# A change to a kernel

A Trainium2 kernel in raw Bass. Each change is traced through the code before it is run; then its result is given, and at the end why.

## The inputs

From the reference program:

~~~python
D_MODEL = 1024
BATCH = 1
SEQ = 256
DEPTH = 2
PLE_DIM = 256
HEAD_DIM = 64
SB_WIDTH = D_MODEL // 4
SB_HEADS = SB_WIDTH // HEAD_DIM
MLA_WIDTH = D_MODEL // 2
MLA_HEADS = MLA_WIDTH // HEAD_DIM
MLA_NOPE_DIM = 64
MLA_ROPE_DIM = 32
MLA_V_DIM = HEAD_DIM
MLA_Q_RANK = 384
MLA_KV_RANK = 256
CONV_WIDTH = D_MODEL // 4
CONV_K = 3
MIX_WIDTH = SB_WIDTH + MLA_WIDTH + CONV_WIDTH
IN_SIZES = (SB_WIDTH, SB_WIDTH, SB_WIDTH,
            MLA_Q_RANK, MLA_KV_RANK, MLA_ROPE_DIM,
            CONV_WIDTH, CONV_WIDTH, CONV_WIDTH)
IN_WIDTH = sum(IN_SIZES)
D_FF = 2816
Q_BLOCK = 128
ROPE_BASE = 10000.0
EPS = 1e-6
NEG_INF = -1e30
GRID_W = 64
CTX_LEN = 256
N_MIXERS = 4
ROPE_THETA = 10000.0
NORM_EPS = 1e-6
NEG_INF_2 = -1e30
DA_HEADS = D_MODEL // (2 * HEAD_DIM)
DA_V_DIM = 2 * HEAD_DIM
SWA_HEADS = D_MODEL // HEAD_DIM
SWA_KV_HEADS = 4
SWA_WINDOW = 128
GA_HEADS = D_MODEL // HEAD_DIM
GA_KV_HEADS = 4
NA_HEADS = D_MODEL // HEAD_DIM
NA_ROWS = 8
NA_COLS = 16
N_GROUPS = 4
def setup_inputs(seed=0):
    out = dict(first_inputs(seed))
    for name, value in second_inputs(seed + 1).items():
        if name != "x":
            out[name + "_2"] = value
    return out
def setup_inputs(seed=0):
    import zlib
    import numpy as np
    out = dict(_drawn_inputs(seed))
    spreads = {}
    factors = {'g_mla_q': 6.288,
     'g_mla_kv': 4.125,
     'g_ffn2_post': 2.867,
     'g_ple_pre': 3.799,
     'mod_b_2': 4.044,
     'norm1_g_2': 8.0,
     'norm2_g_2': 8.0,
     'a_lam_2': 5.555,
     'a_subln_g_2': 8.0,
     'b_sink_2': 8.0,
     'moe_router_g_b_2': 8.0,
     'moe_router_e_b_2': 8.0,
     'final_g_2': 2.887}
    for name, (base, spread) in spreads.items():
        noise = np.random.default_rng([zlib.crc32(name.encode()), seed]).standard_normal(out[name].shape)
        drawn = base * np.exp(spread * noise) if base else spread * noise
        out[name] = jnp.asarray(drawn.astype(out[name].dtype))
    for name, factor in factors.items():
        out[name] = (out[name] * factor).astype(out[name].dtype)
    return out
~~~

## The kernel

This version passes the check below. Parts that the changes do not touch are left out, as marked.

~~~python
from contextlib import ExitStack
import numpy as np
import concourse.bass as bass
from concourse import mybir
F32 = mybir.dt.float32
I32 = mybir.dt.int32
ALU = mybir.AluOpType
ACT = mybir.ActivationFunctionType
AX = mybir.AxisListType.X
ENG = mybir.EngineType
P = 128
D = 1024
KT = D // P
S = 256
# ... lines 15 to 20 left out
NE = 32
BLOCK = (32, 32)
LAM_INIT = 0.8 - 0.6
MAXROWS = 32 * NE + 2 * 2 * S
# ... lines 25 to 31 left out
    def up(self, *what):
        self.count[1] += self.each
        self.table[(self.name,) + what] = self.count[1]
        return self.sem, self.each
    def at(self, *what):
        return self.sem, self.known[(self.name,) + what] if self.known else 1
# ... lines 38 to 40 left out
    def last(self):
        return self.sem, self.n
SIGNALS = {
    "pe_setup": "setup_turned cols_turned", "pe_norm": "post_summed norm_summed", "pe_gate_up": "ffn_gu", "pe_down": "ffn_down",
    "pe_mod": "mod_product mod_turned", "pe_mixer": "mx_product mx_pe", "pe_ple": "ple_product ple_p_turned", "pe_tokens": "t_summed",
    "pe_project": "pr_tile pr_rot", "pe_values": "v_tile", "pe_attend": "sc_done tw_turned av_done", "pe_out": "o_turned out_tile",
# ... lines 47 to 53 left out
    "dve_tokens": "t_gain t_recip t_normed", "dve_project": "pr_cos pr_sin pr_out", "dve_values": "v_out_dve",
    "dve_attend": "sc_dve wt_dve tw_dve av_out_dve", "dve_out": "o_recip o_scaled out_added", "dve_router": "r_logits_out r_dve",
    "dve_moe": "moe_combined moe_added", "dve_rows": "xr_step", "dve_picked": "xs_step", "dve_final": "final_step",
    "pool_setup": "zeros_set upad_zero", "pool_squares": "squares conv_u", "pool_moe": "pool_ended", "pool_pairs": "xs_paired",
}
# ... lines 59 to 65 stand in the diff
def common_constants():
    sel = np.zeros((P, 2))
    for g in range(4):
        sel[32 * g, 0] = sel[32 * g + 1, 1] = 1
    return {"ident": np.eye(P), "ones": np.ones((P, P)), "sel": sel}
# ... lines 71 to 113 left out
    at, where = 0, {}
# ... lines 115 to 120 left out
class Kernel:
# ... lines 122 to 128 left out
        self.arena = stack.enter_context(nc.sbuf_tensor("arena", [P, ARENA], F32))
        self.ps = stack.enter_context(nc.psum_tensor("ps", [P, 8, BANK], F32))
# ... lines 131 to 150 left out
    def first_memory(self):
# ... lines 152 to 154 left out
        self.eps, self.zero = self.take(1), self.take(2)
        self.cols2 = self.take(2, P)
        self.mod = self.take(DEPTH * 48, 2)
# ... lines 158 to 194 left out
        self.ybuf = self.nc.dram_tensor("expert_out", [MAXROWS + 2 * P, D], F32).ap()
# ... lines 196 to 198 left out
        self.g1 = [C[:, l * KT:(l + 1) * KT] for l in range(DEPTH)]
        self.g2 = [C[:, (2 + l) * KT:(3 + l) * KT] for l in range(DEPTH)]
        self.gf, self.subln = C[:, 32:40], C[:, 56:57]
        a = self.a
        tmp = [t[:, 0, 0:P] for t in (self.cvb, self.cvc, self.cvh)]
        self.rows = [(self.rowst, [a[n].rearrange("l (k p) -> (l k) p", p=P) for n in GAINS]),
                     (tmp[0], [a["g_mla_q"].rearrange("l (k p) -> (l k) p", p=P), a["g_mla_kv"].rearrange("l (k p) -> (l k) p", p=P),
                               a["w_conv"].rearrange("l j (k p) -> (l j k) p", p=P)]),
                     (tmp[1], [a["norm1_g_2"].rearrange("l (k p) -> (l k) p", p=P), a["norm2_g_2"].rearrange("l (k p) -> (l k) p", p=P),
                               a["final_g_2"].rearrange("(k p) -> k p", p=P), a["c_2"].rearrange("o (k p) -> (o k) p", p=P),
                               a["c_ctx_2"].rearrange("(k p) -> k p", p=P), a["a_subln_g_2"]]),
# ... lines 210 to 215 left out
        self.slots2 = [self.take(4096) for _ in range(6)]
        self.const2 = self.constants("constants_const2", second_constants(), 1850)
        self.h2 = self.take(KT, 2 * S)
        self.Q, self.K, self.V = (self.take(KT, 2 * S) for _ in range(3))
        self.pad = self.arena[:, self.top:self.top + 4096]
        self.sqb = self.take(4, BANK)
        self.take(KT * S - 4 * BANK)
        self.rscale2 = self.take(S)
        self.pr2 = self.take(2, 2 * BANK)
        self.at = self.take(2, 4 * P)
        self.lnA = self.take(2, 2 * KT)
        self.st = self.take(4, 16)
        self.ss, self.sink = self.take(32), self.take(16)
# ... lines 229 to 231 left out
        self.Kflat = self.K.rearrange("p a b -> p (a b)")
# ... lines 233 to 239 left out
        at = (i * DEPTH + l) * KT
        return self.cols[:, at:at + KT]
    def gain_mla(self, l):
        at = P
        return self.cols[:, at + l * 3:at + l * 3 + 3], self.cols[:, at + 6 + l * 2:at + 6 + l * 2 + 2]
    def conv_w(self, l, i, j):
        at = P + 10 + (l * 3 + i) * 2 + j
        return self.cols[:, at:at + 1]
    def mod_col(self, l, which, k, s):
        at = l * 48 + which * 8 + k
        return self.mod[:, at, s:s + 1]
def sp_setup(k):
    sp, s, a = k.nc.sync, k.s, k.a
# ... lines 253 to 255 left out
    sp, s, a = k.nc.sync, k.s, k.a
# ... lines 257 to 261 left out
    for i, (dst, parts) in enumerate(k.rows):
# ... lines 263 to 306 left out
    V, s = k.nc.vector, k.s
# ... lines 308 to 320 left out
    V, s = k.nc.vector, k.s
# ... lines 322 to 325 left out
    V, s = k.nc.vector, k.s
    prod = k.cq[:, 1, 0:2 * 64].rearrange("p (a b) -> p a b", a=2)
    lv = k.lt.rearrange("p (a t) b -> p a t b", t=2)
    step = s["lam_step"]
# ... lines 330 to 341 left out
    V, s, t, R = k.nc.vector, k.s, k.rope_t, ROPE
    step = s["rope_step"]
# ... lines 344 to 389 left out
        last = pe.matmul(k.ps[:, 0, 0:S], k.c["ones"], k.sq[:, t, :], start=(t == 0), stop=(t == 7))
    last.then_inc(*s["post_summed"].up(l, name))
def dve_post_norm(k, l, name, y, gain):
    V, s, r = k.nc.vector, k.s, k.rscale[:, 0:S]
# ... lines 394 to 457 left out
    V, s, r = k.nc.vector, k.s, k.rscale[:, S:2 * S]
# ... lines 459 to 464 left out
    slot = (c + f) % 2
# ... lines 466 to 474 left out
    sp, s = k.nc.sync, k.s
# ... lines 476 to 480 left out
    sp, s = k.nc.sync, k.s
    wg, wu, wd = (k.a[n].rearrange("l (k p) f -> p (l k) f", p=P) for n in FFN_W[f])
    def gate_up(c):
        slot, g, u, _ = ffn_views(k, f, c)
# ... lines 485 to 487 left out
        slot, _, _, d = ffn_views(k, f, c)
# ... lines 489 to 512 left out
        slot, g, u, _ = ffn_views(k, f, T // 2)
# ... lines 514 to 527 left out
        slot, _, _, d = ffn_views(k, f, T // 2)
# ... lines 529 to 539 left out
        slot, g, u, _ = ffn_views(k, f, 0)
# ... lines 541 to 583 left out
        last = pe.matmul(k.ps[32 * g:32 * g + 32, bank, :], k.cs[:, t, :], k.mslots[slot][:, t, :], start=(t % 2 == 0), stop=(t % 2 == 1),
                         tile_position=(0, 32 * g), skip_group_check=True)
# ... lines 586 to 590 left out
        last = pe.matmul(k.ps[:, bank, at + 2 * q:at + 2 * q + 2], row[:, q * P:(q + 1) * P], k.c["sel"], start=True, stop=True, skip_group_check=True)
    last.then_inc(*s["mod_turned"].up(l, m))
def dve_modulation_out(k, l, m, bank, at):
    V, s = k.nc.vector, k.s
# ... lines 595 to 624 left out
    V, s = k.nc.vector, k.s
# ... lines 626 to 654 left out
SCORE_BANKS = (5, 0, 6, 4, 7, 1)
# ... lines 656 to 662 left out
def score_group(k, g):
    bank = SCORE_BANKS[g]
# ... lines 665 to 667 left out
def sp_mixer(k, l):
    sp, s, a = k.nc.sync, k.s, k.a
# ... lines 670 to 672 left out
        at, n = IN_AT[name]
# ... lines 674 to 698 left out
    rows = k.ybuf.rearrange("(n p) d -> p n d", p=P)
# ... lines 700 to 712 left out
    pe, s, c, ps, h = k.nc.tensor, k.s, k.c, k.ps, k.h
    done, on = s["mx_product"], s["mx_pe"]
# ... lines 715 to 724 left out
        for bank, name in enumerate(("q", "k")):
# ... lines 726 to 734 left out
        last = product("cq", j, k.banks(4, 2, S)[:, j, :], k.hu)
# ... lines 736 to 742 left out
        last = pe.matmul(ps[ROPE, 7, 0:S], w[:, t, 256:288], h[:, t, :], start=(t == 0), stop=(t == KT - 1), tile_position=(0, 64), skip_group_check=True)
# ... lines 744 to 746 left out
        last = pe.matmul(ps[:, 5, 0:S], c["ones"], k.sq[:, t, :], start=(t == 0), stop=(t == 2), skip_group_check=True)
# ... lines 748 to 753 left out
        last = pe.matmul(ps[:, 2 + hd % 2, (hd // 2) * P:(hd // 2 + 1) * P], k.sbk[r, hd // 2, P:S], k.sbq[r, hd // 2, P:S],
                         start=True, stop=True, skip_group_check=True)
# ... lines 756 to 758 left out
        last = pe.matmul(ps[:, 6, 0:S], c["ones"], k.sq[:, 3 + t, :], start=(t == 0), stop=(t == 1), skip_group_check=True)
# ... lines 760 to 833 left out
        at = 2 * (hd % 2) + hd // 2
        pe.matmul(ps[o, 3, (hd // 2) * S:(hd // 2 + 1) * S], k.sbv[:, 0, hd * 64:(hd + 1) * 64], az[:, at, 0:S], start=(hd // 2 == 0), stop=False, skip_group_check=True)
        last = pe.matmul(ps[o, 3, (hd // 2) * S + P:(hd // 2 + 1) * S], k.sbv[:, 1, hd * 64:(hd + 1) * 64], az[:, at, S:S + P],
                         start=False, stop=True, skip_group_check=True)
# ... lines 838 to 853 left out
        last = pe.matmul(ps[o, b, col + P:col + S], k.v[:, 1, hd * 64:(hd + 1) * 64], k.pt[:, hd, S:S + P], start=False, stop=True, skip_group_check=True)
# ... lines 855 to 868 left out
    act, s, ps = k.nc.scalar, k.s, k.ps
    up, on = s["mx_act"], s["mx_pe"]
# ... lines 871 to 890 left out
    act.activation(az, az, ACT.Exp, scale=-1.0).then_inc(*up.up())
    act.wait_ge(*up.last())
    act.activation(az, az, ACT.Ln, bias=1.0).then_inc(*up.up(l, "log"))
# ... lines 894 to 925 left out
def dve_mixer(k, l):
    V, s, c, ps = k.nc.vector, k.s, k.c, k.ps
    up, on = s["mx_dve"], s["mx_pe"]
# ... lines 929 to 982 left out
    scale = float((64 + 32) ** -0.5)
# ... lines 984 to 1028 left out
def sp_ple(k, l):
    sp, s, a = k.nc.sync, k.s, k.a
    wg = a["w_ple_gate"].rearrange("l (k p) f -> p (l k) f", p=P)
    wp = a["w_ple_proj"].rearrange("l (k p) f -> p (l k) f", p=P)
    rows = a["p"].rearrange("l a (t q) d -> q (l a t) d", q=P)
# ... lines 1034 to 1050 left out
    pe, s, ps = k.nc.tensor, k.s, k.ps
# ... lines 1052 to 1103 left out
    V, s = k.nc.vector, k.s
# ... lines 1105 to 1119 left out
def sp_chunk(k, n, slot, src, *before):
    sp, s = k.nc.sync, k.s
    for w in before:
        sp.wait_ge(*w)
    width = src.shape[1] * src.shape[2]
    dst = k.slots2[slot][:, 0:width].rearrange("p (a b) -> p a b", a=src.shape[1])
    sp.dma_start(dst, src).then_inc(*s[f"slot{slot}"].up("chunk", n))
def chunk_view(k, slot, width):
    return k.slots2[slot][:, 0:KT * width].rearrange("p (k f) -> p k f", k=KT)
def columns(w, at, n=512):
    return w.rearrange("(k p) f -> p k f", p=P)[:, :, at:at + n]
def pe_sums(k, tag, t, w):
    pe, s = k.nc.tensor, k.s
    pe.wait_ge(*s["t_squared"].at(tag, t))
    pe.matmul(k.ps[:, 7, 0:w], k.c["ones"], k.sqb[:, t % 4, 0:w], start=(t == 0), stop=(t == KT - 1), skip_group_check=True).then_inc(*s["t_summed"].up(tag, t))
def act_square(k, tag, t, w):
    act, s = k.nc.scalar, k.s
    if t >= 4:
        act.wait_ge(*s["t_summed"].at(tag, t - 4))
    act.activation(k.sqb[:, t % 4, 0:w], k.x[:, t, 0:w], ACT.Square).then_inc(*s["t_squared"].up(tag, t))
def act_modulated(k, tag, which, l, streams):
    act, s = k.nc.scalar, k.s
    r = k.at[:, 0, :]
    act.wait_ge(*s["t_summed"].at(tag, KT - 1))
    for st in streams:
        act.activation(r[:, st * S:(st + 1) * S], k.ps[:, 7, st * S:(st + 1) * S], ACT.Sqrt, scale=1.0 / D, bias=k.eps[:, 0:1]).then_inc(*s["t_root"].up(tag, st))
    for t in range(KT):
        for st in streams:
            H = k.h2[:, t, st * S:(st + 1) * S]
            act.wait_ge(*s["t_normed"].at(tag, t, st))
            act.activation(H, H, ACT.Identity, bias=k.mod_col(l, which, t, st)).then_inc(*s["t_made"].up(tag, t, st))
def dve_modulated(k, tag, which, l, streams):
    V, s = k.nc.vector, k.s
    gains = (k.g1 if which == 0 else k.g2)[l]
    r = k.at[:, 0, :]
    for st in streams:
        at = l * 48 + which * 8 + 8
        V.scalar_tensor_tensor(k.lnA[:, st, 0:KT], k.mod[:, at:at + 8, st], 1.0, gains, ALU.add, ALU.mult).then_inc(*s["t_gain"].up())
    V.wait_ge(*s["t_gain"].last())
    for st in streams:
        V.wait_ge(*s["t_root"].at(tag, st))
        V.reciprocal(r[:, st * S:(st + 1) * S], r[:, st * S:(st + 1) * S]).then_inc(*s["t_recip"].up())
    V.wait_ge(*s["t_recip"].last())
    for t in range(KT):
        for st in streams:
            c = slice(st * S, (st + 1) * S)
            V.scalar_tensor_tensor(k.h2[:, t, c], k.x[:, t, c], k.lnA[:, st, t:t + 1], r[:, c], ALU.mult, ALU.mult).then_inc(*s["t_normed"].up(tag, t, st))
def pe_project(k, tag, first, slots, ntok, tiles, dup=False, made=None, behind=None):
    pe, s = k.nc.tensor, k.s
    def rotate(j):
        pe.wait_ge(*s["pr_copied"].at(tag, j))
        if j >= 2:
            pe.wait_ge(*s["pr_sin"].at(tag, j - 2))
        elif behind:
            pe.wait_ge(*s["pr_sin"].at(behind, 6 + j))
        pe.matmul(k.ps[:, 4 + j % 2, 0:S], k.c["rotx"], k.pr2[:, j % 2, 0:S], start=True, stop=True, skip_group_check=True).then_inc(*s["pr_rot"].up(tag, j))
    n = tiles * 64 if dup else 512
    for j in range(tiles):
        slot = slots[j // 4]
        w = chunk_view(k, slot, n)
        if j % 4 == 0:
            pe.wait_ge(*s[f"slot{slot}"].at("chunk", first + j // 4))
        if j >= 4:
            pe.wait_ge(*s["pr_out"].at(tag, j - 4))
        elif behind:
            pe.wait_ge(*s["pr_out"].at(behind, 4 + j))
        halves = ((0, 64), (64, 64)) if dup else ((0, P),)
        for o, m in halves:
            c0 = j * 64 if dup else (j % 4) * P
            for t in range(KT):
                if made is not None and j == 0:
                    pe.wait_ge(*made[t])
                last = pe.matmul(k.ps[o:o + m, j % 4, 0:ntok], w[:, t, c0:c0 + m], k.h2[:, t, 0:ntok], start=(t == 0), stop=(t == KT - 1),
                                 tile_position=(0, o), skip_group_check=True)
        last.then_inc(*s["pr_tile"].up(tag, j))
        if j > 0:
# ... lines 1196 to 1222 stand in the diff
    for c in range(0, cols, 512):
        m = min(512, cols - c)
        slot = slots[c // 512]
        w = chunk_view(k, slot, m)
        pe.wait_ge(*s[f"slot{slot}"].at("chunk", first + c // 512))
# ... lines 1228 to 1234 left out
def act_values(k, tag, l, cols):
    act, s = k.nc.scalar, k.s
    for n in range(1, cols // min(512, cols) * 4, 2):
        m = min(512, cols)
        act.wait_ge(*s["v_tile"].at(tag, n))
        act.activation(k.vtok[l][:, n % 4, n // 4 * 512:n // 4 * 512 + m], k.ps[:, 6 + n % 2, 0:m], ACT.Copy).then_inc(*s["v_out_act"].up(tag, n))
# ... lines 1241 to 1358 left out
def dve_attend_b(k, items):
# ... lines 1360 to 1362 left out
    for n in range(N + 2):
        if n < N:
            st = k.st[:, n % 4, :]
            sink = k.sink[:, 2 * items[n][0]:2 * items[n][0] + 2]
# ... lines 1367 to 1446 left out
class Routing:
# ... lines 1448 to 1452 left out
    def choice_tiles(self):
        nt = self.nt
# ... lines 1455 to 1478 left out
    def step(self, name, g, i, per):
        return self.n[name].sem, g * per + i + 1
class Picked(Routing):
    def __init__(self, k, l):
# ... lines 1483 to 1499 left out
        self.yring = k.at.rearrange("p a b -> p (a b)")
# ... lines 1501 to 1507 stand in the diff
        self.numbers(l)
# ... lines 1509 to 1535 left out
def expert_slots(e):
    return ((2, 3, 4), (5, 0, 1), (6, 7, 9))[e % 3]
# ... lines 1538 to 1549 stand in the diff
    slot = (row_slots if l else expert_slots)(e)[i]
    w = k.a[f"moe_w_{name}_2"]
    if i < 2:
        src = w.rearrange("l e (p k) f -> p (l e) (k f)", p=P)[:, e + l * NE, :]
        dst = k.wslots[slot]
    else:
        q = P // BLOCK[l]
        src = w.rearrange("l e (q p j) d -> p (l e q) (j d)", q=q, p=P)[:, (e + l * NE) * q:(e + l * NE + 1) * q, :]
        dst = k.wslots[slot].rearrange("p (q d) -> p q d", q=q)
    sp.dma_start(dst, src).then_inc(*s[f"slot{slot}"].up("expert", l, e))
def sp_experts_rows(k, m, first):
    sp, s, l = k.nc.sync, k.s, m.l
    for p in range(3 * NE):
        sp.wait_ge(*(first[ROW_SLOTS[p]] if p < 10 else s["moe_ended"].at(l, "expert", (p - 10) // 3)))
        sp_expert_part(k, l, p // 3, p % 3)
def sp_experts(k, m, first):
    sp, s, l = k.nc.sync, k.s, m.l
    for e in range(NE):
        if e >= 3:
            sp.wait_ge(*s["moe_ended"].at(l, "expert", e - 3))
# ... lines 1570 to 1573 left out
def pe_count(k, m):
    pe, s, ps, c, l, nt = k.nc.tensor, k.s, k.ps, k.c, m.l, m.nt
# ... lines 1576 to 1584 left out
def dve_first_of(k, m, vals, n, mx, eq, oh):
    V, r, nt = k.nc.vector, k.s["r_dve"], m.nt
# ... lines 1587 to 1596 left out
def dve_choice(k, m):
    V, s, ps, c, l, nt, BL = k.nc.vector, k.s, k.ps, k.c, m.l, m.nt, m.BL
# ... lines 1599 to 1655 left out
def first_block(k, m, e, engine):
    nc, last = k.nc, MAXROWS // m.BL
    loaded = nc.values_load(m.ibase[0:1, e:e + 1], engines=(engine,), min_val=0, max_val=last, skip_runtime_bounds_check_because="sums of block counts")
    held = nc.alloc_registers(f"first_block{nc.next_id()}", engines=(engine,))
    nc.regs_alu(held, loaded, 0, op=ALU.max)
    return nc.snap(held, min_val=0, max_val=last)
# ... lines 1662 to 1752 left out
def act_project_picked(k, m):
# ... lines 1754 to 1775 left out
    act.activation(m.root.rearrange("p (t c) -> p t c", t=4)[:, :, 0], ps[:, 3, 144:148], ACT.Sqrt, scale=1.0 / D, bias=k.eps[:, 0:1]).then_inc(*s["xs_root"].up())
    act.activation(k.lnA[:, 0, KT:KT + 1], k.eps, ACT.Exp)
    act.wait_ge(*s["xs_turned"].at("root"))
    act.activation(m.rootT, ps[:, 1, 0:P], ACT.Copy).then_inc(*s["xs_row"].up())
def dve_project_picked(k, m):
    V, s = k.nc.vector, k.s
    for j in range(KT):
        V.wait_ge(*s["out_tile"].at(0, j))
        for st in range(2):
            X = k.x[:, j, st * S:(st + 1) * S]
# ... lines 1786 to 1789 left out
        if j == 1:
            V.wait_ge(*s["xs_prepared"].at("bias"))
            for st in range(2):
                last = V.tensor_tensor(m.bias2[:, st, :], k.ps[:, 3, 36 * st:36 * st + 36], m.bias, ALU.add)
            last.then_inc(*s["xs_step"].up("bias"))
def dve_picked_factors(k, m):
    V, s = k.nc.vector, k.s
# ... lines 1797 to 1803 stand in the diff
        V.tensor_tensor(m.shifts[:, st, :, :], k.c["ident"].unsqueeze(1).broadcast_to([P, KT, P]), shift.unsqueeze(2).broadcast_to([P, KT, P]), ALU.mult).then_inc(*r.up())
    V.wait_ge(*r.last())
    for st in range(2):
        V.tensor_reduce(m.wsum[:, 36 * st:36 * st + 36], m.wsh[:, st, :, :].rearrange("p k e -> p e k"), AX, ALU.add)
        V.tensor_tensor(m.wp[:, st, :, :], m.wr, m.gains[:, st, :].unsqueeze(2).broadcast_to([P, KT, 36]), ALU.mult)
    V.memset(m.root, 0.0)
    V.memset(m.zero, 0.0).then_inc(*r.up("factors"))
def act_router_picked(k, m):
# ... lines 1812 to 1814 left out
    for t, half in HALVES:
        act.wait_ge(*s["xs_shifted"].at(t, half))
        act.activation(permuted(m.rows[:, t, :], half), k.ps[:, HALF_BANKS[t, half], :].rearrange("p (j a b) -> p b j a", j=4, b=KT), ACT.Copy,
                       scale=m.r[:, t:t + 1]).then_inc(*s["xs_out"].up(t, half))
# ... lines 1819 to 1848 left out
def pe_experts_picked(k, m):
    pe, s, ps, l, BL, W, F = k.nc.tensor, k.s, k.ps, m.l, m.BL, m.W, m.F
# ... lines 1851 to 1856 left out
    for e in range(NE):
# ... lines 1858 to 1862 left out
        with pe.Fori(first_block(k, m, e, ENG.PE), first_block(k, m, e + 1, ENG.PE)) as g:
# ... lines 1864 to 1878 left out
            pe.wait_ge(*s[f"slot{sl[2]}"].at("expert", l, e))
            pe.wait_ge(*m.step("h_ready", g, 1, 1))
            pe.wait_ge(*m.step("y_ready", g, 0, 1))
# ... lines 1882 to 1886 left out
        pe.matmul(ps[0:32, 0, 511:512], k.c["ident"][:, 0:32], k.c["ident"][:, 0:1], start=True, stop=True, skip_group_check=True).then_inc(*s["moe_ended"].up(l, "expert", e))
def act_experts_picked(k, m):
    act, s, ps, l, BL, W = k.nc.scalar, k.s, k.ps, m.l, m.BL, m.W
    act.wait_ge(*s["r_dve"].at(l, "based"))
    act.wait_ge(*m.step("x_picked", 0, 1, 1))
    act.activation(m.xe, ps[:, 1, 0:256], ACT.Copy).then_inc(m.n["x_out"].sem, 1)
    for e in range(NE):
        with act.Fori(first_block(k, m, e, ENG.Activation), first_block(k, m, e + 1, ENG.Activation)) as g:
# ... lines 1895 to 1897 left out
            act.wait_ge(*m.step("x_picked", g, 2, 1))
            act.activation(m.xe, ps[:, 1, 0:256], ACT.Copy).then_inc(m.n["x_out"].sem, 1)
# ... lines 1900 to 1906 stand in the diff
    act.wait_ge(*m.step("y_out", g, 0, 64))
    for q in range(4):
        act.dma_start(k.ybuf[bass.ds(g * BL, BL), W * q:W * q + W], m.yring[BL * q:BL * q + BL, bass.ds(((g + 1) & 1) * W, W)]).then_inc(m.n["y_out"].sem, 16)
def dve_picked_turned(k, m, g):
    V = k.nc.vector
    V.wait_ge(*m.step("x_turned", g, 1, 1))
    V.tensor_copy(m.xeT.rearrange("p (h j) s -> p j h s", j=2), k.ps[:, 1, 256:512].rearrange("p (j h s) -> p j h s", j=2, h=4)).then_inc(m.n["x_ready"].sem, 1)
# ... lines 1914 to 1920 stand in the diff
    dve_weights(k, m)
    V.tensor_scalar(m.idest, m.dest, 32.0, None, ALU.add).then_inc(*r.up(l, "routed"))
    dve_picked_turned(k, m, 0)
    dve_places(k, m, 1)
    for e in range(NE):
        with V.Fori(first_block(k, m, e, ENG.DVE), first_block(k, m, e + 1, ENG.DVE)) as g:
# ... lines 1927 to 1934 left out
def pool_experts(k, m):
    pool, s, l = k.nc.gpsimd, k.s, m.l
# ... lines 1937 to 1977 stand in the diff
        slot = slots[j // 4]
        w = chunk_view(k, slot, 512)
        if j % 4 == 0:
            pe.wait_ge(*s[f"slot{slot}"].at("chunk", first + j // 4))
# ... lines 1982 to 2030 left out
def act_project_rows(k, m):
    act, s = k.nc.scalar, k.s
    act.activation(k.lnA[:, 0, KT:KT + 1], k.eps, ACT.Sqrt)
    for half in range(2):
        act.wait_ge(*s["xr_turned"].at(4 * half + 3))
        for t in range(2):
            if half or t:
                act.wait_ge(*s["xr_squared"].last())
            act.activation(m.junk, acc_bank(k, t, half), ACT.Square, accum_out=m.ss[:, t, half:half + 1]).then_inc(*s["xr_squared"].up(t, half))
        if half:
            act.wait_ge(*s["xr_step"].at("summed"))
            act.activation(m.r, m.r, ACT.Sqrt, scale=1.0 / D, bias=k.eps[:, 0:1]).then_inc(*s["xr_root"].up())
        for t in range(2):
            act.activation(token_rows(k, t, 2 * half, 2), acc_bank(k, t, half), ACT.Copy).then_inc(*s["xr_out"].up(t, half))
def dve_project_rows(k, m):
    V, s = k.nc.vector, k.s
    for j in range(KT):
        V.wait_ge(*s["out_tile"].at(1, j))
        X = k.x[:, j, 0:S]
        V.scalar_tensor_tensor(X, k.ps[:, j % 3, 0:S], k.mod_col(1, 2, j, 0), X, ALU.mult, ALU.add).then_inc(*s["out_added"].up(1, j))
# ... lines 2051 to 2054 left out
def dve_row_factors(k, m):
    V, s, c = k.nc.vector, k.s, m.c
# ... lines 2057 to 2064 stand in the diff
    V.wait_ge(*r.last())
    V.tensor_reduce(m.wsum, m.wsh.rearrange("p k e -> p e k"), AX, ALU.add).then_inc(*r.up())
    V.tensor_tensor(m.wp, m.wr, m.gain.unsqueeze(2).broadcast_to([P, KT, 36]), ALU.mult).then_inc(*r.up())
    V.tensor_tensor(m.stairs[:, 0, :].rearrange("p (a b) -> p a b", a=8), c["stair"].rearrange("p (a b) -> p a b", a=8),
                    m.gain.unsqueeze(2).broadcast_to([P, 8, 16]), ALU.mult).then_inc(*r.up())
    V.memset(m.zero, 0.0).then_inc(*r.up())
    V.tensor_tensor(m.gates, k.c["ident"].unsqueeze(1).broadcast_to([P, KT, P]), gate.unsqueeze(2).broadcast_to([P, KT, P]), ALU.mult).then_inc(*r.up("factors"))
def dve_row_factors_out(k, m):
# ... lines 2073 to 2075 left out
    V.tensor_tensor(m.bias2, k.ps[:, 3, 0:36], m.bias, ALU.add).then_inc(*r.up())
    V.tensor_copy(m.cols.rearrange("p i k -> p (i k)"), k.ps[:, 3, 64:80]).then_inc(*r.up())
    V.tensor_copy(m.gate5, k.ps[:, 3, 128:384]).then_inc(*r.up("factors_out"))
def act_router_rows(k, m):
    act, s, l = k.nc.scalar, k.s, m.l
    act.wait_ge(*s["r_logits"].at(l))
    act.dma_start(final_gain(k), k.a["final_g_2"].rearrange("(o u c) -> o u c", o=1, u=4).broadcast_to([P, 4, 256])).then_inc(*s["gain_in"].up())
# ... lines 2083 to 2088 left out
def dve_router_rows(k, m):
    V, s, ps, nt = k.nc.vector, k.s, k.ps, m.nt
# ... lines 2091 to 2105 left out
def pe_pick(k, m, bank=1):
    for t in range(2):
        for q in range(4):
            rows = token_rows(k, t, 0, 4).rearrange("p u (r v c) -> p v c u r", v=4, c=2)[:, q, :, :, :]
# ... lines 2110 to 2122 left out
def pe_experts_rows(k, m):
    pe, s, ps, l, BL, W, F = k.nc.tensor, k.s, k.ps, m.l, m.BL, m.W, m.F
# ... lines 2125 to 2169 left out
    total = first_block(k, m, NE, ENG.PE)
# ... lines 2171 to 2213 left out
def dve_turned(k, m, g):
    V = k.nc.vector
    gain, shift = (m.cols[:, i, :].rearrange("p (h j) -> p j h", j=2).unsqueeze(3).broadcast_to([P, 2, 4, 32]) for i in range(2))
    X = m.xeT.rearrange("p (h j) s -> p j h s", j=2)
# ... lines 2218 to 2276 left out
def sp_program(k, ms, out):
# ... lines 2278 to 2286 left out
    sp.wait_ge(*s["zeroed"].at(1, D // 2))
# ... lines 2288 to 2290 left out
    for n in range(6):
        sp_chunk(k, n, n, columns(w, 512 * n))
    w = a["a_w_o_2"][0]
    sp_chunk(k, 6, 0, columns(w, 0), s["pr_tile"].at("q0", 3))
    sp_chunk(k, 7, 1, columns(w, 512), s["pr_tile"].at("q0", 7))
    sp_experts(k, ms[0], {2: s["pr_tile"].at("k0", 3), 3: s["pr_tile"].at("k0", 7), 4: s["v_tile"].at("v0", 3), 5: s["v_tile"].at("v0", 7),
                          0: s["out_tile"].at(0, 3), 1: s["out_tile"].at(0, 7), 6: s["xs_shifted"].at(*HALVES[-1]), 7: s["xs_shifted"].at(*HALVES[-1]), 9: s["out_tile"].at(0, 7)})
    w = a["b_w_qkv_2"][0]
# ... lines 2299 to 2308 stand in the diff
    sp_final(k, out)
def pe_program(k, ms):
# ... lines 2311 to 2323 left out
    pe.wait_ge(*s["pr_out"].at("k0", 7))
# ... lines 2325 to 2327 left out
    pe_attention_a_end(k)
    pe.wait_ge(*s["o_out"].at(7))
# ... lines 2330 to 2340 stand in the diff
    pe.wait_ge(*s["v_out_act"].at("v1", 3))
    pe_attend(k, 1, items_b())
    pe.wait_ge(*s["av_out_act"].at(1, 15))
    pe_project_rows(k, ms[1], 12, (0, 1), k.h2)
# ... lines 2345 to 2347 left out
def act_program(k, ms):
# ... lines 2349 to 2362 left out
    act.wait_ge(*s["zeroed"].at(1, D // 2))
    act.activation(k.lnA[:, 0, KT:KT + 1], k.eps, ACT.Sqrt)
    for t in range(KT):
        act_square(k, "a0", t, 2 * S)
    act_modulated(k, "a0", 0, 0, (0, 1))
    act_project(k, "q0", k.Q, 2 * S, 8)
    act_project(k, "k0", k.K, 2 * S, 8, behind="q0")
# ... lines 2370 to 2390 stand in the diff
    act_project_rows(k, ms[1])
    act_router_rows(k, ms[1])
    act_experts_rows(k, ms[1])
    act_final(k)
def dve_program(k, ms):
# ... lines 2396 to 2403 left out
    V.wait_ge(*s["zeroed"].at(1, D // 2))
    dve_modulated(k, "a0", 0, 0, (0, 1))
    V.wait_ge(*s["const2"].at())
    dve_project(k, "q0", k.Q, 2 * S, 8)
    dve_project(k, "k0", k.K, 2 * S, 8)
    dve_values(k, "v0", 0, D)
    dve_attend_a(k, items_a())
    dve_attention_a_end(k)
# ... lines 2412 to 2421 stand in the diff
    dve_attend_b(k, items_b())
# ... lines 2423 to 2466 left out
~~~

## The check

Each version is built for the chip and then run in the instruction-level simulator with its race detector on. The run must end, and the outputs must be finite and agree with the reference within bounds. A version can fail by a data race, a semaphore race, a deadlock, NaN or inf, wrong values, a read of memory that it has not written, or a refusal by the build. The simulator fills memory that was never written with NaN and refuses most reads of bytes that still belong to an earlier tile. The race detector takes semaphore waits and drains, with what follows from them, as order. Queue order serves between TensorE's matmuls and transposes, except in the row-tile case below; on another engine it does not order a compute instruction's write after an earlier compute instruction's read, whatever the distance. It also counts as data races, when nothing orders them, two engines on one PSUM bank and 32-partition quadrant, reads included; two matmuls from different row tiles of one tiling mode into one bank and quadrant; and two Pool instructions in which different Q7 cores both read or both write the same 16 partitions, the cores being counted from each operand's start partition. A wait on an engine's compute instruction covers its earlier compute instructions. Most reads of SBUF or PSUM bytes last written under another tensor's name are refused, padding included.

## Change 1, to the kernel above

~~~diff
--- before.py
+++ after.py
@@ -59,7 +59,7 @@
 LOADS = """
 const0 const1 const2 pos_in x_in ctx_in rows0 rows1 rows2 rows3 lam_in
 arrive0 arrive1 arrive2 arrive3 arrive_uq arrive_ukv p_in mod_in0 mod_in1 zeroed
-slot0 slot1 slot2 slot3 slot4 slot5 slot6 slot7 slot8 slot9 const3 gain_in sink_in router_in gathered0 gathered1 gathered2 gathered3 stored
+slot0 slot1 slot2 slot3 slot4 slot5 slot6 slot7 slot8 slot9 const30 const31 gain_in sink_in router_in0 router_in1 gathered0 gathered1 gathered2 gathered3 stored stored_last
 """.split()
 PICKED_BLOCKS = "picks x_picked x_out x_turned x_ready gated silu hidden h_turned h_ready down y_ready y_out".split()
 ROW_BLOCKS = "picks x_picked x_out x_turned x_ready gated silu hidden h_turned h_ready down y_ready puts puts_turned puts_out half_put".split()
@@ -1196,27 +1196,31 @@
             rotate(j - 1)
     rotate(tiles - 1)
 def act_project(k, tag, dst, ntok, tiles, behind=None):
+    for j in range(tiles):
+        act_project_tile(k, tag, dst, ntok, j, behind)
+def act_project_tile(k, tag, dst, ntok, j, behind=None):
     act, s = k.nc.scalar, k.s
+    act.wait_ge(*s["pr_tile"].at(tag, j))
+    if j >= 2:
+        act.wait_ge(*s["pr_out"].at(tag, j - 2))
+    elif behind:
+        act.wait_ge(*s["pr_out"].at(behind, 6 + j))
+    act.activation(k.pr2[:, j % 2, 0:S], k.ps[:, j % 4, 0:S], ACT.Copy).then_inc(*s["pr_copied"].up(tag, j))
+    if ntok > S:
+        act.activation(dst[:, j, S:2 * S], k.ps[:, j % 4, S:2 * S], ACT.Copy).then_inc(*s["pr_copied"].up(tag, j, "ctx"))
+def dve_project(k, tag, dst, ntok, tiles):
     for j in range(tiles):
-        act.wait_ge(*s["pr_tile"].at(tag, j))
-        if j >= 2:
-            act.wait_ge(*s["pr_out"].at(tag, j - 2))
-        elif behind:
-            act.wait_ge(*s["pr_out"].at(behind, 6 + j))
-        act.activation(k.pr2[:, j % 2, 0:S], k.ps[:, j % 4, 0:S], ACT.Copy).then_inc(*s["pr_copied"].up(tag, j))
-        if ntok > S:
-            act.activation(dst[:, j, S:2 * S], k.ps[:, j % 4, S:2 * S], ACT.Copy).then_inc(*s["pr_copied"].up(tag, j, "ctx"))
-def dve_project(k, tag, dst, ntok, tiles):
+        dve_project_tile(k, tag, dst, ntok, j)
+def dve_project_tile(k, tag, dst, ntok, j):
     V, s = k.nc.vector, k.s
-    for j in range(tiles):
-        tmp = k.pr2[:, j % 2, 0:S]
-        V.wait_ge(*(s["pr_copied"].at(tag, j, "ctx") if ntok > S else s["pr_copied"].at(tag, j)))
-        V.tensor_tensor(dst[:, j, 0:S], k.ps[:, j % 4, 0:S], k.c["cosx"], ALU.mult).then_inc(*s["pr_cos"].up(tag, j))
-        V.wait_ge(*s["pr_rot"].at(tag, j))
-        V.tensor_tensor(tmp, k.ps[:, 4 + j % 2, 0:S], k.c["sinx"], ALU.mult).then_inc(*s["pr_sin"].up(tag, j))
-        V.wait_ge(*s["pr_cos"].last())
-        V.wait_ge(*s["pr_sin"].last())
-        V.tensor_tensor(dst[:, j, 0:S], dst[:, j, 0:S], tmp, ALU.add).then_inc(*s["pr_out"].up(tag, j))
+    tmp = k.pr2[:, j % 2, 0:S]
+    V.wait_ge(*(s["pr_copied"].at(tag, j, "ctx") if ntok > S else s["pr_copied"].at(tag, j)))
+    V.tensor_tensor(dst[:, j, 0:S], k.ps[:, j % 4, 0:S], k.c["cosx"], ALU.mult).then_inc(*s["pr_cos"].up(tag, j))
+    V.wait_ge(*s["pr_rot"].at(tag, j))
+    V.tensor_tensor(tmp, k.ps[:, 4 + j % 2, 0:S], k.c["sinx"], ALU.mult).then_inc(*s["pr_sin"].up(tag, j))
+    V.wait_ge(*s["pr_cos"].last())
+    V.wait_ge(*s["pr_sin"].last())
+    V.tensor_tensor(dst[:, j, 0:S], dst[:, j, 0:S], tmp, ALU.add).then_inc(*s["pr_out"].up(tag, j))
 def pe_values(k, tag, first, slots, cols):
     pe, s = k.nc.tensor, k.s
     n = 0
@@ -1501,7 +1505,7 @@
         self.wsh = K[:, 3072:3648].rearrange("p (s k e) -> p s k e", s=2, k=KT)
         self.shift_rows = k.pad[:, 2048:4096].rearrange("p (s d) -> p s d", s=2)
         self.rows = k.hflat.rearrange("p (t d) -> p t d", t=4)
-        self.g2 = k.Kflat.rearrange("p (t d) -> p t d", t=4)
+        self.g1, self.g2 = k.slots2[0].rearrange("p (t d) -> p t d", t=4), k.Kflat.rearrange("p (t d) -> p t d", t=4)
         self.n = {n: Signal(k, f"picked_{n}", [k.stack.enter_context(k.nc.semaphore(f"picked_{n}")), 0]) for n in PICKED_BLOCKS}
 class Rows(Routing):
     def __init__(self, k, l):
@@ -1538,12 +1542,12 @@
 ROW_SLOTS = (2, 3, 4, 5, 7, 9, 6, 0, 1, 8)
 def row_slots(e):
     return [ROW_SLOTS[(3 * e + i) % 10] for i in range(3)]
-def act_router_load(k, m):
-    act, a, l, s = k.nc.scalar, k.a, m.l, k.s["router_in"]
-    act.dma_start(m.wr[:, :, 0:4], a["moe_router_g_2"][l].rearrange("(k p) e -> p k e", p=P)).then_inc(*s.up())
-    act.dma_start(m.wr[:, :, 4:36], a["moe_router_e_2"][l].rearrange("(k p) e -> p k e", p=P)).then_inc(*s.up())
-    act.dma_start(m.bias[:, 0:4], a["moe_router_g_b_2"][l:l + 1, :].broadcast_to([P, 4])).then_inc(*s.up())
-    act.dma_start(m.bias[:, 4:36], a["moe_router_e_b_2"][l:l + 1, :].broadcast_to([P, 32])).then_inc(*s.up(l))
+def router_load(k, queue, m):
+    a, l, s = k.a, m.l, k.s[f"router_in{m.l}"]
+    queue.dma_start(m.wr[:, :, 0:4], a["moe_router_g_2"][l].rearrange("(k p) e -> p k e", p=P)).then_inc(*s.up())
+    queue.dma_start(m.wr[:, :, 4:36], a["moe_router_e_2"][l].rearrange("(k p) e -> p k e", p=P)).then_inc(*s.up())
+    queue.dma_start(m.bias[:, 0:4], a["moe_router_g_b_2"][l:l + 1, :].broadcast_to([P, 4])).then_inc(*s.up())
+    queue.dma_start(m.bias[:, 4:36], a["moe_router_e_b_2"][l:l + 1, :].broadcast_to([P, 32])).then_inc(*s.up(l))
 def sp_expert_part(k, l, e, i):
     sp, s = k.nc.sync, k.s
     name = ("gate", "up", "down")[i]
@@ -1797,7 +1801,7 @@
     r = s["xs_step"]
     for st in range(2):
         V.scalar_tensor_tensor(m.gains[:, st, :], k.mod[:, 32:40, st], 1.0, k.g2[0], ALU.add, ALU.mult).then_inc(*r.up("gains"))
-    V.wait_ge(*s["router_in"].at(0))
+    V.wait_ge(*s["router_in0"].at(0))
     for st in range(2):
         shift = k.mod[:, 24:32, st]
         V.tensor_tensor(m.wsh[:, st, :, :], m.wr, shift.unsqueeze(2).broadcast_to([P, KT, 36]), ALU.mult)
@@ -1900,7 +1904,12 @@
             act_store_rows(k, m, g)
             act.wait_ge(*m.step("down", g, 1, 1))
             act.activation(m.yring[:, bass.ds((g & 1) * W, W)], ps[:, 3, 0:W], ACT.Copy).then_inc(m.n["y_ready"].sem, 1)
-    act_store_rows(k, m, first_block(k, m, NE, ENG.Activation))
+    act_store_last(k, m, first_block(k, m, NE, ENG.Activation))
+def act_store_last(k, m, g):
+    act, BL, W = k.nc.scalar, m.BL, m.W
+    act.wait_ge(*m.step("y_ready", g, 0, 1))
+    for q in range(4):
+        act.dma_start(k.ybuf[bass.ds(g * BL, BL), W * q:W * q + W], m.yring[BL * q:BL * q + BL, bass.ds(((g + 1) & 1) * W, W)]).then_inc(*k.s["stored_last"].up(q))
 def act_store_rows(k, m, g):
     act, BL, W = k.nc.scalar, m.BL, m.W
     act.wait_ge(*m.step("y_ready", g, 0, 1))
@@ -1914,7 +1923,7 @@
 def dve_experts_picked(k, m):
     V, s, ps, l, F = k.nc.vector, k.s, k.ps, m.l, m.F
     r = s["r_dve"]
-    V.wait_ge(*s["const3"].at(0))
+    V.wait_ge(*s["const30"].at(0))
     V.tensor_copy(m.at_pick, m.dest).then_inc(*r.up())
     V.wait_ge(*r.last())
     dve_places(k, m, 0, wait=False)
@@ -1937,41 +1946,165 @@
     pool.wait_ge(*s["r_dve"].at(l, "based"))
     total = first_block(k, m, NE, ENG.Pool)
     pool.wait_ge(*s["moe_ended"].at(l, "expert", NE - 1))
-    pool.wait_ge(*m.step("y_out", total + 1, 0, 64))
+    pool.wait_ge(*m.step("y_out", total, 0, 64))
+    pool.wait_ge(*s["stored_last"].at(3))
     pool.tensor_tensor(m.nb, m.nb, m.nb, ALU.add).then_inc(*s["pool_ended"].up(l))
     for t in range(m.nt):
-        for i, home in enumerate((m.rows, m.g2)):
+        for i, home in enumerate((m.g1, m.g2)):
             pool.indirect_dma_start(home[:, t, :], None, k.ybuf, bass.IndirectOffsetOnAxis(ap=m.idest[:, i, t:t + 1], axis=0)).then_inc(*s[f"gathered{t}"].up(l, i))
-def act_combine(k, m):
+def act_weigh(k, m, t):
     act, s, l = k.nc.scalar, k.s, m.l
-    act.wait_ge(*s["pool_ended"].at(l))
-    for t in range(m.nt):
-        act.wait_ge(*s[f"gathered{t}"].at(l, 1))
-        act.activation(m.rows[:, t, :], m.rows[:, t, :], ACT.Copy, scale=m.w[:, 0, t:t + 1]).then_inc(*s["moe_weighed"].up(l, t))
-def dve_combine(k, m):
-    V, s, l, nt = k.nc.vector, k.s, m.l, m.nt
-    V.wait_ge(*s["pool_ended"].at(l))
-    for t in range(-1, nt):
-        if t + 1 < nt:
-            V.wait_ge(*s["moe_weighed"].at(l, t + 1))
-            V.scalar_tensor_tensor(m.rows[:, t + 1, :], m.g2[:, t + 1, :], m.w[:, 1, t + 1:t + 2], m.rows[:, t + 1, :], ALU.mult, ALU.add).then_inc(*s["moe_combined"].up(l, t + 1))
-        for n in (2 * t, 2 * t + 1) if t >= 0 else ():
-            V.wait_ge(*s["moe_turned"].at(l, n))
-            for j in range(4):
-                i = 4 * (n % 2) + j
-                X = k.x[:, i, t * P:(t + 1) * P]
-                last = V.scalar_tensor_tensor(X, k.ps[:, n % 4, j * P:(j + 1) * P], k.mod_col(l, 5, i, t // 2), X, ALU.mult, ALU.add)
-            last.then_inc(*s["moe_added"].up(l, n))
-def pe_combine(k, m):
+    act.wait_ge(*s[f"gathered{t}"].at(l, 1))
+    act.activation(m.g1[:, t, :], m.g1[:, t, :], ACT.Copy, scale=m.w[:, 0, t:t + 1]).then_inc(*s["moe_weighed"].up(l, t))
+def dve_weigh(k, m, t):
+    V, s, l = k.nc.vector, k.s, m.l
+    V.wait_ge(*s["moe_weighed"].at(l, t))
+    V.scalar_tensor_tensor(m.g1[:, t, :], m.g2[:, t, :], m.w[:, 1, t:t + 1], m.g1[:, t, :], ALU.mult, ALU.add).then_inc(*s["moe_combined"].up(l, t))
+def pe_turn_results(k, m, t, g, bank):
     pe, s, l = k.nc.tensor, k.s, m.l
-    for n in range(2 * m.nt):
-        t, g = n // 2, n % 2
-        pe.wait_ge(*s["moe_combined"].at(l, t))
-        if n >= 4:
-            pe.wait_ge(*s["moe_added"].at(l, n - 4))
-        for j in range(4):
-            last = pe.transpose(k.ps[:, n % 4, j * P:(j + 1) * P], m.rows[:, t, (4 * g + j) * P:(4 * g + j + 1) * P], k.c["ident"])
-        last.then_inc(*s["moe_turned"].up(l, n))
+    pe.wait_ge(*s["moe_combined"].at(l, t))
+    for j in range(4):
+        last = pe.transpose(k.ps[:, bank, j * P:(j + 1) * P], m.g1[:, t, (4 * g + j) * P:(4 * g + j + 1) * P], k.c["ident"])
+    last.then_inc(*s["moe_turned"].up(l, t, g))
+def dve_add_results(k, m, t, g, bank):
+    V, s, l = k.nc.vector, k.s, m.l
+    V.wait_ge(*s["moe_turned"].at(l, t, g))
+    for j in range(4):
+        i = 4 * g + j
+        X = k.x[:, i, t * P:(t + 1) * P]
+        last = V.scalar_tensor_tensor(X, k.ps[:, bank, j * P:(j + 1) * P], k.mod_col(l, 5, i, t // 2), X, ALU.mult, ALU.add)
+    last.then_inc(*s["moe_added"].up(l, t, g))
+def act_square_part(k, m, t, g):
+    act, s, l = k.nc.scalar, k.s, m.l
+    act.wait_ge(*s["moe_added"].at(l, t, g))
+    act.activation(k.sqb[:, (2 * t + g) % 4, :].rearrange("p (j c) -> p j c", j=4), k.x[:, 4 * g:4 * g + 4, t * P:(t + 1) * P], ACT.Square).then_inc(*s["t_squared"].up("a1", t, g))
+def pe_sum_part(k, t, g, bank):
+    pe, s = k.nc.tensor, k.s
+    pe.wait_ge(*s["t_squared"].at("a1", t, g))
+    for j in range(4):
+        last = pe.matmul(k.ps[:, bank, 0:P], k.c["ones"], k.sqb[:, (2 * t + g) % 4, j * P:(j + 1) * P], start=(g == 0 and j == 0), stop=(g == 1 and j == 3), skip_group_check=True)
+    last.then_inc(*s["t_summed"].up("a1", t, g))
+def act_root_part(k, t, bank):
+    act, s = k.nc.scalar, k.s
+    act.wait_ge(*s["t_summed"].at("a1", t, 1))
+    act.activation(k.at[:, 0, t * P:(t + 1) * P], k.ps[:, bank, 0:P], ACT.Sqrt, scale=1.0 / D, bias=k.eps[:, 0:1]).then_inc(*s["t_root"].up("a1", t))
+def dve_factor_part(k, t):
+    V, s = k.nc.vector, k.s
+    r = k.at[:, 0, t * P:(t + 1) * P]
+    V.wait_ge(*s["t_root"].at("a1", t))
+    V.reciprocal(r, r).then_inc(*s["t_recip"].up("a1", t))
+def act_shift_stream(k, t, st):
+    act, s = k.nc.scalar, k.s
+    H = k.h2[:, t, st * S:(st + 1) * S]
+    act.wait_ge(*s["t_normed"].at("a1", t, st))
+    act.activation(H, H, ACT.Identity, bias=k.mod_col(1, 0, t, st)).then_inc(*s["t_made"].up("a1", t, st))
+def dve_norm_stream(k, t, st):
+    V, s = k.nc.vector, k.s
+    c = slice(st * S, (st + 1) * S)
+    V.scalar_tensor_tensor(k.h2[:, t, c], k.x[:, t, c], k.lnA[:, st, t:t + 1], k.at[:, 0, c], ALU.mult, ALU.mult).then_inc(*s["t_normed"].up("a1", t, st))
+def pe_queries_between(k, m):
+    pe, s = k.nc.tensor, k.s
+    for t in range(2):
+        for g in range(2):
+            pe_turn_results(k, m, t, g, 2 * t + g)
+    for t in range(2):
+        for g in range(2):
+            pe_sum_part(k, t, g, 6 + t)
+    for j in range(KT):
+        w = chunk_view(k, (2, 3)[j // 4], 512)
+        if j % 4 == 0:
+            pe.wait_ge(*s[f"slot{(2, 3)[j // 4]}"].at("chunk", 8 + j // 4))
+        if j >= 4:
+            pe.wait_ge(*s["pr_out"].at("q1", j - 4))
+        for t in range(KT):
+            if j == 0:
+                pe.wait_ge(*s["t_made"].at("a1", t, 0))
+            last = pe.matmul(k.ps[:, j % 4, 0:S], w[:, t, (j % 4) * P:(j % 4 + 1) * P], k.h2[:, t, 0:S], start=(t == 0), stop=(t == KT - 1), skip_group_check=True)
+        last.then_inc(*s["pr_tile"].up("q1", j))
+        if j > 0:
+            pe_rotate_queries(k, j - 1)
+        if j == 1:
+            pe_turn_results(k, m, 2, 0, 6)
+            pe_turn_results(k, m, 2, 1, 7)
+        if j == 2:
+            for g in range(2):
+                pe.wait_ge(*s["moe_added"].at(0, 2, g))
+                pe_turn_results(k, m, 3, g, 6 + g)
+        if j == 4:
+            pe.wait_ge(*s["moe_added"].at(0, 3, 1))
+            for t in (2, 3):
+                for g in range(2):
+                    pe_sum_part(k, t, g, 4 + t)
+    pe_rotate_queries(k, KT - 1)
+def pe_rotate_queries(k, j):
+    pe, s = k.nc.tensor, k.s
+    pe.wait_ge(*s["pr_copied"].at("q1", j))
+    if j >= 2:
+        pe.wait_ge(*s["pr_sin"].at("q1", j - 2))
+    pe.matmul(k.ps[:, 4 + j % 2, 0:S], k.c["rotx"], k.pr2[:, j % 2, 0:S], start=True, stop=True, skip_group_check=True).then_inc(*s["pr_rot"].up("q1", j))
+def act_queries_between(k, m):
+    act, s = k.nc.scalar, k.s
+    act.activation(k.lnA[:, 0, KT:KT + 1], k.eps, ACT.Sqrt)
+    act.wait_ge(*s["pool_ended"].at(0))
+    act_weigh(k, m, 0)
+    act_weigh(k, m, 1)
+    for t in range(2):
+        for g in range(2):
+            act_square_part(k, m, t, g)
+    for t in range(2):
+        act_root_part(k, t, 6 + t)
+    for t in range(KT):
+        act_shift_stream(k, t, 0)
+    act_weigh(k, m, 2)
+    act_weigh(k, m, 3)
+    for j in range(KT):
+        act_project_tile(k, "q1", k.Q, S, j)
+        if j == 2:
+            for t in (2, 3):
+                for g in range(2):
+                    act_square_part(k, m, t, g)
+        if j == 4:
+            for t in (2, 3):
+                act_root_part(k, t, 4 + t)
+        if j == 5:
+            act_shift_stream(k, 0, 1)
+            act_shift_stream(k, 1, 1)
+        if j >= 6:
+            for t in range(3 * j - 16, 3 * j - 13):
+                act_shift_stream(k, t, 1)
+def dve_queries_between(k, m):
+    V, s = k.nc.vector, k.s
+    V.wait_ge(*s["pool_ended"].at(0))
+    for st in range(2):
+        V.scalar_tensor_tensor(k.lnA[:, st, 0:KT], k.mod[:, 56:64, st], 1.0, k.g1[1], ALU.add, ALU.mult).then_inc(*s["t_gain"].up())
+    dve_weigh(k, m, 0)
+    dve_weigh(k, m, 1)
+    for t in range(2):
+        for g in range(2):
+            dve_add_results(k, m, t, g, 2 * t + g)
+    V.wait_ge(*s["t_gain"].last())
+    for t in range(2):
+        dve_factor_part(k, t)
+    V.wait_ge(*s["t_recip"].last())
+    for t in range(KT):
+        dve_norm_stream(k, t, 0)
+    dve_weigh(k, m, 2)
+    dve_weigh(k, m, 3)
+    for j in range(KT):
+        dve_project_tile(k, "q1", k.Q, S, j)
+        if j < 2:
+            for g in range(2):
+                dve_add_results(k, m, 2 + j, g, 6 + g)
+        if j == 4:
+            for t in (2, 3):
+                dve_factor_part(k, t)
+            V.wait_ge(*s["t_recip"].last())
+        if j == 5:
+            dve_norm_stream(k, 0, 1)
+            dve_norm_stream(k, 1, 1)
+        if j >= 6:
+            for t in range(3 * j - 16, 3 * j - 13):
+                dve_norm_stream(k, t, 1)
 def pe_project_rows(k, m, first, slots, src):
     pe, s, ps = k.nc.tensor, k.s, k.ps
     for j in range(KT):
@@ -2057,8 +2190,8 @@
     r = s["xr_step"]
     shift, scale, gate = (k.mod[:, 48 + 8 * i:56 + 8 * i, 0] for i in (3, 4, 5))
     V.scalar_tensor_tensor(m.gain, scale, 1.0, k.g2[1], ALU.add, ALU.mult).then_inc(*r.up())
-    V.wait_ge(*s["router_in"].at(1))
-    V.wait_ge(*s["const3"].at(1))
+    V.wait_ge(*s["router_in1"].at(1))
+    V.wait_ge(*s["const31"].at(1))
     V.tensor_tensor(m.wsh, m.wr, shift.unsqueeze(2).broadcast_to([P, KT, 36]), ALU.mult).then_inc(*r.up())
     V.tensor_tensor(m.stairs[:, 1, :].rearrange("p (a b) -> p a b", a=8), c["stair"].rearrange("p (a b) -> p a b", a=8),
                     shift.unsqueeze(2).broadcast_to([P, 8, 16]), ALU.mult).then_inc(*r.up())
@@ -2299,10 +2432,13 @@
     sp_chunk(k, 8, 2, columns(w, 0), s["moe_ended"].at(0, "expert", 30))
     sp_chunk(k, 9, 3, columns(w, 512))
     sp_chunk(k, 10, 4, columns(w, D, S))
-    sp_chunk(k, 11, 5, columns(w, D + S, S), s["moe_ended"].at(0, "expert", 31))
+    sp_chunk(k, 11, 5, columns(w, D + S, S), s["gathered1"].at(0, 1))
     w = a["b_w_o_2"][0]
-    sp_chunk(k, 12, 0, columns(w, 0))
+    sp_chunk(k, 12, 0, columns(w, 0), s["moe_combined"].at(0, 3))
     sp_chunk(k, 13, 1, columns(w, 512))
+    sp.dma_start(k.sink, a["b_sink_2"].broadcast_to([P, 16])).then_inc(*s["sink_in"].up())
+    router_load(k, sp, ms[1])
+    sp.dma_start(*ms[1].const3).then_inc(*s["const31"].up(1))
     done, probs_read = s["sc_done"].at(1, 15), s["tw_turned"].at(1, 15, 1)
     sp_experts_rows(k, ms[1], {2: s["pr_tile"].at("q1", 3), 3: s["pr_tile"].at("q1", 7), 4: s["pr_tile"].at("k1", 3), 5: s["v_tile"].at("v1", 3),
                                7: done, 9: done, 6: probs_read, 0: s["out_tile"].at(1, 3), 1: s["out_tile"].at(1, 7), 8: s["out_tile"].at(1, 7)})
@@ -2330,11 +2466,8 @@
     pe_project_picked(k, ms[0], 6, (0, 1), k.Q)
     pe_count(k, ms[0])
     pe_experts_picked(k, ms[0])
-    pe_combine(k, ms[0])
-    for t in range(KT):
-        pe_sums(k, "a1", t, 2 * S)
-    pe_project(k, "q1", 8, (2, 3), S, 8, made=[s["t_made"].at("a1", t, 1) for t in range(KT)])
-    pe_project(k, "k1", 10, (4,), 2 * S, 4, dup=True, behind="q1")
+    pe_queries_between(k, ms[0])
+    pe_project(k, "k1", 10, (4,), 2 * S, 4, dup=True, made=[s["t_made"].at("a1", t, 1) for t in range(KT)], behind="q1")
     pe_values(k, "v1", 11, (5,), S)
     pe.wait_ge(*s["pr_out"].at("k1", 3))
     pe.wait_ge(*s["v_out_dve"].at("v1", 2))
@@ -2370,21 +2503,12 @@
     act_values(k, "v0", 0, D)
     act_attend_a(k, items_a())
     act_attention_a_end(k)
-    act_router_load(k, ms[0])
-    act.dma_start(*ms[0].const3).then_inc(*s["const3"].up(0))
+    router_load(k, act, ms[0])
+    act.dma_start(*ms[0].const3).then_inc(*s["const30"].up(0))
     act_project_picked(k, ms[0])
     act_router_picked(k, ms[0])
     act_experts_picked(k, ms[0])
-    act_combine(k, ms[0])
-    act.activation(k.lnA[:, 0, KT:KT + 1], k.eps, ACT.Sqrt)
-    act.wait_ge(*s["moe_added"].at(0, 7))
-    for t in range(KT):
-        act_square(k, "a1", t, 2 * S)
-    act_modulated(k, "a1", 0, 1, (0, 1))
-    act.dma_start(k.sink, k.a["b_sink_2"].broadcast_to([P, 16])).then_inc(*s["sink_in"].up())
-    act_router_load(k, ms[1])
-    act.dma_start(*ms[1].const3).then_inc(*s["const3"].up(1))
-    act_project(k, "q1", k.Q, S, 8)
+    act_queries_between(k, ms[0])
     act_project(k, "k1", k.K, 2 * S, 4, behind="q1")
     act_values(k, "v1", 1, S)
     act_attend_b(k, items_b())
@@ -2412,10 +2536,7 @@
     dve_project_picked(k, ms[0])
     dve_router_picked(k, ms[0])
     dve_experts_picked(k, ms[0])
-    dve_combine(k, ms[0])
-    V.wait_ge(*s["moe_added"].last())
-    dve_modulated(k, "a1", 0, 1, (0, 1))
-    dve_project(k, "q1", k.Q, S, 8)
+    dve_queries_between(k, ms[0])
     dve_project(k, "k1", k.K, 2 * S, 4)
     dve_values(k, "v1", 1, S)
     V.wait_ge(*s["sink_in"].at())
~~~

### Trace

1. Hunks in order.
- LOADS: `const3` and `router_in` split per layer, `stored_last` added.
- `act_project` and `dve_project` split into per-tile functions.
- `Picked`: new `self.g1` on `k.slots2[0]`.
- `act_router_load` becomes `router_load(k, queue, m)`.
- `router_in0` and `const30` waits for layer 0, `router_in1` and `const31` for layer 1.
- `act_store_last`: last four stores of `yring` count on `stored_last`. The Pool wait drops from `total + 1` to `total`, plus `stored_last`.
- Gathers land in `m.g1`, `m.g2`. Combine is split into weigh, turn, add, square, sum and root parts.
- `pe/act/dve_queries_between`: banks 0 to 3 for results and q1 tiles, 4 and 5 for rotation, 6 and 7 for sums and late results.
- `sp_program`: chunk 11 waits `gathered1`, chunk 12 (slot 0) waits `moe_combined` (0,3); sink, router and const loads move to SP.
- The PE, ACT and DVE programs call the new functions.

2. Per-tile project functions. Trip j=0 waits `pr_tile` 0 and copies bank 0 to `pr2[0]`. Trip j=2 waits `pr_out` 0; j=7 waits `pr_out` 5. The bodies equal the old loops, so the order within a tile is the same.

3. Stores. `step("y_out", g, 0, 64)` returns g*64+1. Stores g = 0..total-1 give total*64 on `y_out`, and the last gives 4*16 = 64 on `stored_last`; `.at(3)` is 64. The old target was one batch of 64 higher, so the new target fits the same offset. Does the last store need the `y_out` wait it lost? It writes ybuf rows at g*BL, disjoint from the earlier ones, and reads the half made ready by `y_ready`. It has its own semaphore, so the shared-count hazard that the Trainium skill's DMA page describes does not arise. Pool waits on both before `pool_ended`, so the root's later write to `k.at[:, 0, ...]` is after both reads of `yring`.

4. Gather target. Slot 0 was last loaded for expert 31 (31 % 3 = 1, slots 5, 0, 1). Pool waits `moe_ended` of expert 31 before the gathers, so the PE reads of those weights are over. The size is 4 x 1024 = 4096 columns, exactly slot 0. `g1[:, t, :]` is written by the gather before `gathered{t}` reaches (0,1), since both gathers of t must land for the full count.

5. PE banks, first part. `pe_turn_results` for t=0,1 writes banks 0,1,2,3; sums go to banks 6 and 7. Can tile j=0 in bank 0 meet DVE still adding from it? It waits `t_made` (t,0), which follows `t_normed`, which DVE issues after all four adds. The same wait follows ACT's roots from banks 6 and 7, so `pe_turn_results` (2,0) and (2,1) at j=1 find those banks read.

6. Deadlock run. DVE weighs 2 and 3, then takes tile 0 and needs `pr_rot` 0. PE sends it at j=1 before the turn of t=2, whose `moe_combined` is already raised. DVE then adds t=2. PE j=2: tile, rotate 1, wait `moe_added` (0,2,g), turn t=3 into 6 and 7. DVE j=1 needs rotate 1, which came earlier, and adds t=3. ACT j=2 squares t=2,3; PE j=4 waits `moe_added` (0,3,1) and `t_squared`, both earlier. ACT j=4 roots; DVE j=4 needs rotate 4, sent by PE at j=5, whose tile needs only `pr_out` 1. Then j=6 shifts t=2,3,4 and j=7 shifts 5,6,7. Each wait points backwards; no cycle appears.

7. `sqb` slots. (2t+g)%4 gives 0 to 3 for t=0,1 and again 0 to 3 for t=2,3. ACT overwrites them after `act_root_part(1)` waited `t_summed` (1,1), which covers the earlier sums on PE. Sum groups: start only at g=0, j=0, in bank 6 for t=2 and bank 7 for t=3, each finished in turn, so no open group loses its bits.

8. k1 and v1. `made` uses `t_made` (t,1), raised after all stream-0 shifts and after the roots. `behind="q1"` covers banks 0 to 3 and 4, 5. Banks 6 and 7 were read by the roots before those waits pass.

9. Chunk 12 on SP: `sp_chunk(k, 12, 0, columns(w, 0), s["moe_combined"].at(0, 3))`. The destination is `k.slots2[0][:, 0:4096]`, all of `m.g1`. Who reads `m.g1` last? PE: `pe.transpose(..., m.g1[:, t, (4 * g + j) * P:...], ident)`, raising `moe_turned`. `moe_combined` (0,3) is raised by DVE's `dve_weigh(k, m, 3)`, which writes `g1[:, 3]` and comes before the PE read of it. Does anything else order SP behind the PE?

10. SP's preceding waits are `moe_ended` 30 and `gathered1` (0,1), both older than the turns. After the value `moe_combined` (0,3), DVE goes to `dve_project_tile` 0. PE turns t=2 only after q1 tile 1, and t=3 only after q1 tile 2 and `moe_added` (0,2,g). That `moe_added` comes from DVE after `moe_combined` (0,3). So the t=3 transposes can only start after the event that frees SP to issue the DMA. `g1[:, 3]` is slot columns 3072 to 4095, inside the DMA's destination. No wait joins `moe_turned` (0,3,1) to SP.

11. Are t=0,1 safe? DVE's adds of t=0,1 come before its weigh of 3, so their transposes are done. For t=2 the turn waits only `moe_combined` (0,2) and its place in the PE queue; nothing puts it before SP. Both t=2 and t=3 reads are therefore unordered with the DMA write. The DMA engines are separate from PE's queue, and only a semaphore orders them.

12. Remaining places. Chunk 11 into slot 5 waits `gathered1`, issued after Pool waited expert 31, so slot 5 is free. Chunk 13 into slot 1 is likewise free. Router and const loads to `ms[1]` now start earlier, but the layout of those buffers is left out, so nothing is concluded. Chunks 8 and 9 in slots 2 and 3 are as before. Operands are legal: transposes write fp32 PSUM, ACT and DVE read PSUM, and Pool touches SBUF only.

13. Weighing. The stores, banks, counts and queues hold. The one fault is certain on every schedule as a missing order: the w_o chunk overwrites slot 0 while the combined rows of t=2 and t=3 are still to be transposed. Wrong values might follow, but the race detector meets the unordered PE read and DMA write in any case. The forecast is a data race in SBUF.

Verdict before the run: it fails with a data race (chance of passing: 4 in 100).

### Result

The version failed with a data race.

~~~text
RaceCondition: Single-core race (core 0)
WRITE(arena) without proper synchronization with prior op READ(arena) which is PE instruction #8734, but this WRITE is only synchronized with PE instructions through #8716. The current op is SDMA packets on HWDGE queue of SP (qSPDynamicHW) engines 0,1,2,3,4,5,6,7,8,9,10,11,12,13,14,15 (#314 on engine 0).
Prior Instruction I-10193 :  PE Matmult wait:S[dve_moe]>=7 out=[dt.float32@ps_set+3072:[[4096, 128], [1, 128]]] in=[dt.float32@arena_set:[[53200, 128], [1, 128]], dt.float32@arena_set+6857:[[53200, 128], [1, 128]]] start_tensor_calc=True stop_tensor_calc=True is_transpose=True tile_size=(128, 128) tile_position=(0, 0) 
Current Instruction I-540 :  SP DMACopy wait:S[dve_moe]>=8 out=[dt.float32@arena_set+4809:[[53200, 128], [512, 8], [1, 512]]] in=[dt.float32@in_b_w_o_2_set:[[1024, 128], [131072, 8], [1, 512]]] queue=qSPDynamicHW mode=Copy oob_is_err=True cce_op=AluOpType.bypass single_packet=False ant_dge_precooked=True  update:S[slot0]+=16
~~~

## Trying a fix

Steps 9 to 11 found it. The read at arena 6857 lies 2048 past the DMA's start 4809: `m.g1[:, 2, 0:128]`, turned into bank 6 (3072 = 6 x 512) as PE #8734 behind `dve_moe` 7. The DMA's `dve_moe` 8 orders it only through PE #8716. SP needs `moe_turned` (0,3,1).

~~~diff
--- before.py
+++ after.py
@@ -2435,5 +2435,5 @@
     sp_chunk(k, 11, 5, columns(w, D + S, S), s["gathered1"].at(0, 1))
     w = a["b_w_o_2"][0]
-    sp_chunk(k, 12, 0, columns(w, 0), s["moe_combined"].at(0, 3))
+    sp_chunk(k, 12, 0, columns(w, 0), s["moe_turned"].at(0, 3, 1))
     sp_chunk(k, 13, 1, columns(w, 512))
     sp.dma_start(k.sink, a["b_sink_2"].broadcast_to([P, 16])).then_inc(*s["sink_in"].up())
~~~

`moe_turned` (0,3,1) is raised by the last PE transpose that reads `m.g1`, so it covers t=2 and both halves of t=3. PE reaches it after q1 tile 2, which needs only chunk 8, already issued, so no cycle arises. Chunk 13 follows in the same SP queue, and slot 1 was free already. The remaining risk is the earlier sink load, the earlier router and constant loads, whose homes in `ms[1]` are left out, or another race that the first hid. Chance of passing: 87 in 100.

The patched version passed the check.

The run confirms that waiting for `moe_turned` (0,3,1) closes the race and that no second fault shows in the simulator; the patched version was not run on a chip. The patch cures the fault: it names the last reader of `m.g1`. It gives up the overlap of chunk 12, and of the SP loads queued behind it, with the last transposes. The earlier start of the sink, router and constant loads was not tested alone.

## Why change 1 failed

The rule comes from the message and the code: a write needs an order behind every read of the old bytes, and a wait on the last producer does not give it when reads come after that producer. Before the change the gathers landed in `m.rows` and `m.g2`, so slot 0 had no reader after expert 31, and chunk 11's wait for `moe_ended` 31, ahead of chunk 12 in SP's order, covered it.

The order is missing on a chip too: transposes could read `w_o` weights, and DVE would then add them into `k.x`. The size of that damage is not run.

The trace in hindsight. Steps 9 to 11 decided it, and their finding holds. One phrase of step 10 is too broad: `gathered1` (0,1) is not older than all the turns. The turns of t=0 wait only for `moe_combined` (0,0), which needs `gathered0`, so they may come before `gathered1`. It is older than the turns of t=2 and t=3, on which the race rests.

Step 12 has a false phrase. It says "Pool touches SBUF only", but Pool's gathers read `k.ybuf`, a `dram_tensor`; none of its operands is in PSUM, so nothing turns on this.

The patched version differs from the failing one only in that wait. Its pass settles, for the simulator, the doubts about the store counts in step 3, the banks in steps 5 and 8, the deadlock run in step 6 and the `sqb` reuse in step 7. It also passes the router and const loads, which step 12 left open because their layout is left out, but only behind the later wait: they follow chunk 12 in SP's order, so their earlier start in the failing version is not tested.

To carry over. When a change puts intermediate data into a buffer that a later DMA refills, check that the DMA is ordered behind every reader of that data, by a wait on the last reader or on something that itself follows it. A wait on the last writer is not enough when reads come after it. Recount where that reader sits once its work is interleaved with other tiles.
